# A change to a kernel

A Trainium2 kernel in raw Bass. Each change is traced through the code before it is run; then its result is given, and at the end why.

## The inputs

From the reference program:

~~~python
D_MODEL = 1024
BATCH = 1
SEQ = 256
DEPTH = 2
CHUNK = 64
Q_BLOCK = 128
HEAD_DIM = 64
N_GROUP_HEADS = 4
N_GROUPS = 4
D_MIX = N_GROUPS * N_GROUP_HEADS * HEAD_DIM
EPS = 1e-6
A_HEADS = N_GROUP_HEADS
A_Q_LORA = 192
A_KV_LORA = 128
A_NOPE = 64
A_ROPE = 32
A_V = HEAD_DIM
ROPE_BASE = 10000.0
B_HEADS = N_GROUP_HEADS
B_HALF = HEAD_DIM // 2
B_V = HEAD_DIM
C_HEADS = N_GROUP_HEADS
C_PREV_CHUNKS = 8
C_REL_CLIP = 128
D_HEADS = N_GROUP_HEADS
D_KV_HEADS = 2
D_WINDOW = 128
D_PREV_CHUNKS = D_WINDOW // CHUNK - 1
T5_BUCKETS = 32
T5_MAX_DIST = 128
T5_HEADS = B_HEADS + D_HEADS
PEER_HEADS = 8
PEER_N_KEYS = 128
PEER_EXPERTS = PEER_N_KEYS * PEER_N_KEYS
PEER_D_KEY = 256
PEER_TOPK = 16
PEER_BLOCK = 128
A_COLS = A_Q_LORA + A_KV_LORA + A_ROPE
B_COLS = 3 * B_HEADS * HEAD_DIM
C_COLS = 3 * C_HEADS * HEAD_DIM
D_COLS = D_HEADS * HEAD_DIM + 2 * D_KV_HEADS * HEAD_DIM
P_IN = A_COLS + B_COLS + C_COLS + D_COLS
kernel_name = "hybrid_parallel_heads_peer_encoder"
def setup_inputs(seed: int = 0) -> dict:
    key = jax.random.key(seed)
    ks = jax.random.split(key, 24)
    def nrm(k, shape, scale):
        return jax.random.normal(k, shape, F32) * scale
    def gain(k, shape):
        return 1.0 + 0.02 * jax.random.normal(k, shape, F32)
    return {
        "x": nrm(ks[0], (BATCH, SEQ, D_MODEL), 1.0),
        "norm_mix": gain(ks[1], (DEPTH, D_MODEL)),
        "w_in": nrm(ks[2], (DEPTH, D_MODEL, P_IN), D_MODEL ** -0.5),
        "mla_q_norm": gain(ks[3], (DEPTH, A_Q_LORA)),
        "mla_kv_norm": gain(ks[4], (DEPTH, A_KV_LORA)),
        "w_uq": nrm(ks[5], (DEPTH, A_Q_LORA, A_HEADS * (A_NOPE + A_ROPE)), A_Q_LORA ** -0.5),
        "w_ukv": nrm(ks[6], (DEPTH, A_KV_LORA, A_HEADS * (A_NOPE + A_V)), A_KV_LORA ** -0.5),
        "qkn_a": gain(ks[7], (DEPTH, 2, A_NOPE + A_ROPE)),
        "qkn_b": gain(ks[8], (DEPTH, 2, B_HALF)),
        "diff_lambda": nrm(ks[9], (DEPTH, 4, B_HALF), 0.1),
        "qkn_c": gain(ks[10], (DEPTH, 2, HEAD_DIM)),
        "relpos_c": nrm(ks[11], (DEPTH, C_HEADS, 2 * C_REL_CLIP + 1), 0.1),
        "qkn_d": gain(ks[12], (DEPTH, 2, HEAD_DIM)),
        "sinks_d": nrm(ks[13], (DEPTH, D_HEADS), 0.5),
        "t5_bias": nrm(ks[14], (T5_BUCKETS, T5_HEADS), 0.1),
        "norm_out": gain(ks[15], (DEPTH, D_MIX)),
        "w_out": nrm(ks[16], (DEPTH, D_MIX, D_MODEL), D_MIX ** -0.5),
        "norm_ffn": gain(ks[17], (DEPTH, D_MODEL)),
        "peer_wq": nrm(ks[18], (DEPTH, D_MODEL, PEER_HEADS * PEER_D_KEY), D_MODEL ** -0.5),
        "peer_keys": nrm(ks[19], (DEPTH, PEER_HEADS, 2, PEER_N_KEYS, PEER_D_KEY // 2), (PEER_D_KEY // 2) ** -0.5),
        "peer_u": nrm(ks[20], (DEPTH, PEER_EXPERTS, D_MODEL), D_MODEL ** -0.5),
        "peer_v": nrm(ks[21], (DEPTH, PEER_EXPERTS, D_MODEL), PEER_HEADS ** -0.5),
    }
def setup_inputs(seed=0):
    import zlib
    import numpy as np
    out = dict(_drawn_inputs(seed))
    spreads = {}
    factors = {'mla_q_norm': 3.414, 'qkn_b': 2.897, 'qkn_d': 3.008, 'sinks_d': 64.0}
    for name, (base, spread) in spreads.items():
        noise = np.random.default_rng([zlib.crc32(name.encode()), seed]).standard_normal(out[name].shape)
        drawn = base * np.exp(spread * noise) if base else spread * noise
        out[name] = __import__('jax').numpy.asarray(drawn.astype(out[name].dtype))
    for name, factor in factors.items():
        out[name] = (out[name] * factor).astype(out[name].dtype)
    return out
~~~

## The kernel

This version passes the check below. Parts that the changes do not touch are left out, as marked.

~~~python
from contextlib import ExitStack
import math
import numpy as np
import concourse.bass as bass
from concourse import mybir
F32 = mybir.dt.float32
F32R = mybir.dt.float32r
U32 = mybir.dt.uint32
F16 = mybir.dt.float16
ALU = mybir.AluOpType
ACT = mybir.ActivationFunctionType
X = mybir.AxisListType.X
P = 128
D = 1024
SEQ = 256
# ... lines 16 to 30 left out
PH, NK, TOPK, DK = 8, 128, 16, 128
NSEG = PH * 2
OCT = 8
NO = NK // OCT
NS = 96
DT = SEQ - NS
NPK = PH * TOPK
NR = NPK * NS // P
NH = P - NS
GT = 4
NG4 = DT // GT
NB = 2 * NG4
NA = NK - NB
QA = NA // OCT
EARLY_DOTS = 24
# ... lines 46 to 127 left out
def over(ap, axis, n):
    a = ap.unsqueeze(axis)
    shape = list(a.shape)
    shape[axis] = n
    return a.broadcast_to(shape)
def build(nc, t, out):
    ctx = ExitStack()
    with ctx:
        ctx.enter_context(nc.allow_non_contiguous_dma(reason="gains laid one to a partition"))
        def sb(name, shape, dt=F32):
# ... lines 138 to 148 left out
        grid = sb("grid", [P, 32 * D])
        ident, iota = sb("ident", [P, P]), sb("iota", [P, P])
        rope = sb("rope", [P, 2, NT, 16])
        rowmask, ones = sb("rowmask", [P, 16]), sb("ones", [P, 1])
# ... lines 153 to 164 left out
        wkt = rows_sb[:, 0:SEQ]
# ... lines 166 to 171 left out
        lists = sb("lists", [P, 4, NT * PH * TOPK])
# ... lines 173 to 176 left out
        ikt, jkt, nwkt = (sb(name, [P, SEQ]) for name in ("ikt", "jkt", "nwkt"))
        dots, acts, amount = (sb(name, [P, NR]) for name in ("dots", "acts", "amount"))
        ps = ctx.enter_context(nc.psum_tensor("ps", [P, 8, 512], F32))
# ... lines 180 to 205 left out
        late = part(NA * DT, NB * DT).rearrange("p (a n) -> p a n", n=OCT * DT)
# ... lines 207 to 213 left out
        cqt = nat[:, 0, 0:3 * SEQ].rearrange("p (u t) -> p u t", u=3)
        keyt = ab[:, :].rearrange("p (s k) -> p s k", s=NSEG)
        vt, itf, iti = (part(c, NT * NSEG * TOPK).rearrange("p (n k) -> p n k", k=TOPK) for c in (31744, 32256, 22528))
# ... lines 217 to 219 left out
        pos = ikt[:, :].bitcast(U32).rearrange("p (c k) -> p c k", k=TOPK)
        iota_ps = ps[:, 2, 0:P]
        stat = [ps[:, 3, 384 + 32 * i:416 + 32 * i].rearrange("p (t n) -> p t n", t=NT) for i in range(3)]
        own, helpers = slice(0, NS), slice(NS, P)
        xf = part(NK * DT, KD * DT).rearrange("p (k t) -> p k t", k=KD)
        gelus = part(NK * DT + KD * DT, 4 * DT).rearrange("p (b t) -> p b t", b=4)
        yt = part(23296, KD * SEQ).rearrange("p (k t) -> p k t", k=KD)
        xs, acc = part(25344, D), part(26368, D)
        def y_pair(j):
            return ps[:, YBANKS[j], :].rearrange("p (k t) -> p k t", k=2)[:, :, 0:DT]
        gath = [gath_a[:, b, :] for b in range(4)] + [part(27392 + b * D, D) for b in range(4)]
        gain_row = gath[7][own, :]
# ... lines 232 to 246 left out
        def square_x(tt, half):
            c = slice(half * 512, half * 512 + 512)
            return nc.scalar.activation(junk[:, tt, c], x[:, tt, c], ACT.Square, accum_out=sx[:, half, tt:tt + 1])
        names = {}
        def S(name):
            if name not in names:
                names[name] = sem(name)
            return names[name]
        ld_bias, ld_up, ld_wout, rms_ready = (S(n) for n in ("ld_bias", "ld_up", "ld_wout", "rms_ready"))
        ld_wq = [S(f"ld_wq{c}") for c in range(4)]
        nat_in = [S(f"nat_in{s}") for s in range(OCT)]
        gath_in = [S(f"gath_in{b}") for b in range(OCT)]
        dve_chain = S("dve_chain")
        (xsq_done, xn_ready, xt_done, w_high, w_rest, w_used, h_ready, hsq_ready, sq_used, gqm_ready, hn_ready, rs_used, kr_ready,
         cqt_done, cqt_ready, up_done, up_copied, qka_ready, tr_done, q_evicted, k_evicted,
         sc_done, sc_read, negmax_ready, probs_ready, pt_done, pt_ready, pv_done, o_ready, osq_ready, heads_ready,
         ht_done, x_ready, fh_ready, fl_ready, qp_done, qst_ready, ks_done, sraw_ready,
# ... lines 264 to 270 stand in the diff
            "ht_done x_ready fh_ready fl_ready qp_done qst_ready ks_done sraw_ready "
# ... lines 272 to 290 stand in the diff
                 "wq_rest gain_in"),
                (24, "fh_ready fl_ready"),
                (32, "ld_up"),
                (NG4, "hots_ready hota_act gate_done"),
                (NG4 + 2, "gated"),
                (64, "w_high w_rest w_used"),
                (NB, "gelu_used"),
                ((GT - 1) * NG4, "dist_ready"),
                (NK, "prod_done act_stored y_done"),
                (2 * NR, "gath_used"),
                (32 * NR // OCT, " ".join(f"gath_in{b}" for b in range(OCT))),
                (32 * NO, " ".join(f"nat_in{s}" for s in range(OCT)))):
            for which_ in which.split():
# ... lines 304 to 327 left out
        class Chain:
            def __init__(self, eng, s):
                self.eng, self.s, self.n = eng, s, 0
            def step(self, ins):
                ins.then_inc(self.s, 1)
                self.n = self.n + 1
                self.eng.wait_ge(self.s, self.n)
            def did(self, ins):
                ins.then_inc(self.s, 1)
                self.n = self.n + 1
            def before(self):
                self.eng.wait_ge(self.s, self.n)
        def loop(eng, lo, hi, body):
            with eng.Fori(lo, hi) as q:
                body(q)
# ... lines 343 to 362 left out
        with nc.Block() as block:
            @block.sync
            def _(sp):
                for l in range(DEPTH):
# ... lines 367 to 392 left out
                    else:
                        sp.wait_ge(y_done, past[y_done])
# ... lines 395 to 399 left out
                    if l:
                        sp.wait_ge(gath_used, past[gath_used])
# ... lines 402 to 405 left out
                    sp.wait_ge(heads0_ready, past[heads0_ready] + 2)
# ... lines 407 to 418 left out
                    for s in range(OCT):
                        if s == 4:
                            sp.wait_ge(qp_done, past[qp_done] + NSEG)
# ... lines 422 to 429 left out
                    def fetch_oct_v(q):
                        for s in range(OCT):
                            sp.wait_ge(y_done, past[y_done] + q * OCT + (s + 1 - OCT))
                            fetch_v(q, s)
                    if l == DEPTH - 1:
                        loop(sp, 1, NO, fetch_oct_v)
                        for half in range(2):
                            c = slice(half * 512, half * 512 + 512)
# ... lines 438 to 443 left out
                    else:
                        load_small(l + 1)
                        parts_left = list(WIN_PARTS)
                        for q in range(1, NO):
                            for s in range(OCT):
                                sp.wait_ge(y_done, past[y_done] + q * OCT + (s + 1 - OCT))
                                fetch_v(q, s)
                                freed = (q * OCT + s + 1 - OCT) * DT
                                for w in parts_left:
                                    if 4096 + w[2] <= freed or 4096 + w[2] - CHUNKS[w[0]][1] >= NK * DT:
# ... lines 454 to 456 left out
                        sp.wait_ge(y_done, past[y_done] + NK)
# ... lines 458 to 460 left out
            def _(pool):
                for l in range(DEPTH):
                    past = earlier(l)
                    if l:
                        pool.wait_ge(y_done, past[y_done])
                    for n, (src, w) in enumerate(pieces):
                        if n == NPI + 4:
                            pool.wait_ge(rs0_ready, past[rs0_ready] + 1)
                            for hs in (slice(0, 8), slice(8, HEADS)):
                                nc.gpsimd.tensor_tensor(oall[:, 0, hs, :], oall[:, 0, hs, :], over(rs[:, 0, hs], 2, HD), ALU.mult).then_inc(heads0_ready, 1)
                        pool.wait_ge(w_high, past[w_high] + n + 1)
                        nc.gpsimd.tensor_tensor(wl4[:, n % 4, 0:w], src, wh4[:, n % 4, 0:w].bitcast(F32), ALU.subtract).then_inc(w_rest, 1)
                    pool.wait_ge(xn_ready, past[xn_ready] + 2 * NT)
                    for s in range(NSEG):
                        if s >= 2:
                            pool.wait_ge(qp_done, past[qp_done] + s - 1)
                        pool.wait_ge(wq_high, past[wq_high] + s + 1)
                        nc.gpsimd.tensor_tensor(wl[:, s % 2, :].rearrange("p (k c) -> p k c", k=KD), wq_seg(s),
                                                wh[:, s % 2, :].bitcast(F32).rearrange("p (k c) -> p k c", k=KD),
# ... lines 480 to 498 stand in the diff
                    past = earlier(l)
                    def tr(dst, src):
                        return nc.tensor.transpose(dst, src, ident[:, :])
                    def mm(dst, a, b, first, last):
                        return nc.tensor.matmul(dst, a, b, start=first, stop=last)
                    if l == 0:
                        pe.wait_ge(s_ident, 16)
                    def turn_input(tt, k, src, done, last=NT - 1):
                        c = k % 2 * SEQ + tt * P
# ... lines 508 to 521 left out
                    def piece(n, banks, k, c0=0, fresh=0):
# ... lines 523 to 526 left out
                        for i, (a_, w_) in enumerate(((fh, wh4), (fh, wl4), (fl, wh4))):
# ... lines 528 to 531 left out
                            for tt in range(NT):
                                tk = slice(tt * P, (tt + 1) * P)
                                ins = mm(ps[:, banks[tt], c0:c0 + w], a_[:, k, tk], w_[:, n % 4, 0:w], k == 0 and i == 0, k == KORDER[-1] and i == 2)
                        ins.then_inc(w_used, 1)
                    def project(c, lo=0, hi=KD):
                        if c >= 2 and lo == 0:
                            pe.wait_ge(h_ready, past[h_ready] + (2 * c - 2 if c < NWC - 1 else 2 * c))
                        if c == 3:
                            pe.wait_ge(up_copied, past[up_copied] + NT)
                        for n in range(lo, hi):
                            piece(c * KD + n, [in_bank(c, tt) for tt in range(NT)], KORDER[n], in_col(c), n + 1 if c == 0 else 0)
                    def turn_compressed():
                        pe.wait_ge(hn_ready, past[hn_ready] + 1)
                        for tt in range(NT):
                            for u, (c, n) in enumerate(((0, AQK), (AQK, AQK), (Q_LORA, KV_LORA))):
                                ins = tr(ps[0:n, u // 2, (u % 2) * SEQ + tt * P:(u % 2) * SEQ + tt * P + P], h[:, tt, c:c + n])
                        ins.then_inc(cqt_done, 1)
                    def up_project():
                        pe.wait_ge(cqt_ready, past[cqt_ready] + 1)
                        pe.wait_ge(ld_up, past[ld_up] + 32)
                        for tt in range(NT):
# ... lines 553 to 557 left out
                            mm(ps[:, 2 + 4 * tt, 0:384], cqt[0:AQK, 1, tk], wuq[:, 1, :], False, True).then_inc(up_done, 1)
# ... lines 559 to 673 left out
                    def rest_seg(s):
                        pe.wait_ge(wq_rest, past[wq_rest] + s + 1)
                        for k in range(KD):
                            ins = mm(ps[:, 4 + s % 2, 0:SEQ], wl[:, s % 2, k * DK:(k + 1) * DK], fh[:, k, :], False, k == KD - 1)
                        ins.then_inc(qp_done, 1)
# ... lines 679 to 689 left out
                    for s in range(2, NSEG):
# ... lines 691 to 697 left out
                    key_scores(NSEG - 1)
                    def product(q, s):
                        pe.wait_ge(nat_in[s], past[nat_in[s]] + q * 16 + 16)
                        if not isinstance(q, int) or q * OCT + s >= 4:
                            pe.wait_ge(act_stored, past[act_stored] + q * OCT + (s - 3))
                        for k in range(KD):
                            ins = mm(ps[:, UBANKS[s % 4], 0:DT], slots[s][:, k * P:(k + 1) * P], xf[:, k, :], k == 0, k == KD - 1)
                        ins.then_inc(prod_done, 1)
                    def turn_lists():
                        pe.wait_ge(lists_ready, past[lists_ready] + 1)
                        for n, src in enumerate((ik, jk, best)):
                            for tt in range(NT):
                                ins = tr(ps[:, 6 + n // 2, (n % 2) * SEQ + tt * P:(n % 2) * SEQ + tt * P + P],
                                         src[:, tt * 8:tt * 8 + 8, :].rearrange("p n k -> p (n k)"))
                        ins.then_inc(lists_t, 1)
# ... lines 713 to 720 left out
                    def early_oct(q):
                        for s in range(OCT):
                            product(q, s)
                    def late_oct(q):
                        for s in range(OCT):
                            product(q, s)
                            if s % 2 == 0:
# ... lines 728 to 735 stand in the diff
                    def block_v(q, s):
                        pe.wait_ge(nat_in[s], past[nat_in[s]] + q * 16 + 16 * (NO + 1))
                        first, last = isinstance(q, int) and q + s == 0, isinstance(q, int) and q * OCT + s == NK - 1
                        for k in range(KD):
                            ins = mm(block_y(k), slots[s][:, k * P:(k + 1) * P], at(grid8, q, s), first and k % 2 == 0, last and k % 2 == 1)
                            if last and k % 2 and k < KD - 1:
                                ins.then_inc(y_chunk, 1)
                        ins.then_inc(y_done, 1)
                    pe.wait_ge(gated, past[gated] + NG4 + 2)
                    pe.wait_ge(act_stored, past[act_stored] + NK - 2)
                    for s in range(OCT):
                        if s == 1:
                            pe.wait_ge(gelu_used, past[gelu_used] + NB)
                        block_v(0, s)
                    def oct_v(q):
                        for s in range(OCT):
# ... lines 752 to 758 stand in the diff
                            pe.wait_ge(turned_by, past[turned_by] + k // 4 + 1)
                        for tt in range(NT):
                            ins = tr(ps[:, 4 + k // 4 * 2 + tt, k % 4 * P:k % 4 * P + P], yt[:, k, tt * P:tt * P + P])
                        if k % 4 == 3:
                            ins.then_inc(y_turned, 1)
            @block.scalar
            def _(act):
                for l in range(DEPTH):
# ... lines 767 to 778 left out
                    def evict(n):
# ... lines 780 to 784 left out
                        if nw:
                            if n >= 2:
                                act.wait_ge(sq_used, past[sq_used] + n - 1)
                            A(hsq[:, n % 2, 0:nw], src[:, 0:nw], ACT.Square, scale=rsx[:, tt, :]).then_inc(hsq_ready, 1)
                        A(h[:, tt, a:a + w], src, ACT.Copy, scale=rsx[:, tt, :]).then_inc(h_ready, 1)
# ... lines 790 to 793 left out
                    def evict_units(g, part_=None):
                        bank = UBANK[g]
                        act.wait_ge(tr_done, past[tr_done] + UORDER.index(g) + 1)
                        if g in outs:
                            for qu, u in outs[g] if part_ is None else outs[g][4 * part_:4 * part_ + 4]:
                                ins = A(qt[:, qu, :], ps[:, bank, u * SEQ:(u + 1) * SEQ], ACT.Copy, scale=gqm[:, qu:qu + 1])
                        else:
                            dst = qt[0:AQK, 16 + 2 * (g - 6):18 + 2 * (g - 6), :] if g < 8 else kt[0:AQK, 5 + 2 * (g - 8):7 + 2 * (g - 8), :]
                            ins = A(dst.rearrange("p u t -> p (u t)"), ps[0:AQK, bank, :], ACT.Copy)
                        if part_ != 0:
                            ins.then_inc(q_evicted, 1)
                    def turn_y(chunks):
                        for j in (0, 2):
                            act.wait_ge(y_chunk, chunks + j + 1)
                            A(yt[:, 2 * j:2 * j + 2, NS:], y_pair(j), ACT.Copy).then_inc(yt_act, 1)
                    def high_input(u, lo=0, hi=KD):
                        act.wait_ge(pre_small[l], 16)
                        done, before = ((xt_done, 0), (ht_done, 0), (xt_done, 4))[u]
                        for n in range(lo, hi):
# ... lines 813 to 816 left out
                            A(fh[:, k, :], src, ACT.Copy, scale=gain[:, u, k:k + 1]).then_inc(fh_ready, 1)
                    def high_pieces(a, b):
                        for n in range(a, b):
# ... lines 820 to 828 left out
                            A(wh4[:, n % 4, 0:w], src, ACT.Copy).then_inc(w_high, 1)
                    def up_copy(tt):
                        act.wait_ge(up_done, past[up_done] + tt + 1)
# ... lines 832 to 834 left out
                        A(va[:, tt, :].rearrange("p (h d) -> p h d", h=4), kv[:, :, NOPE:], ACT.Copy).then_inc(up_copied, 1)
                    if l:
                        act.wait_ge(y_done, past[y_done] - 3)
# ... lines 838 to 851 left out
                    act.wait_ge(lam_ready, past[lam_ready] + 1)
                    A(lamt[:, 2:4], lamt[:, 0:2], ACT.Exp).then_inc(lam_ready, 1)
# ... lines 854 to 891 left out
                    def turned(g):
# ... lines 893 to 895 left out
                        A(pt[g % 2], ps[:, 3 + g % 3, :], ACT.Copy).then_inc(pt_ready, 1)
                    def root_of(src, dst, n):
                        act.wait_ge(mean_ready, past[mean_ready] + n)
                        A(dst, src, ACT.Sqrt).then_inc(root_ready, 1)
# ... lines 900 to 922 left out
                    def high_q(s):
# ... lines 924 to 927 left out
                        if s >= 2:
                            act.wait_ge(qp_done, past[qp_done] + s - 1)
                        A(wh[:, s % 2, :].rearrange("p (k c) -> p k c", k=KD), wq_seg(s), ACT.Copy).then_inc(wq_high, 1)
# ... lines 931 to 935 left out
                    def raw_scores(s):
                        act.wait_ge(ks_done, past[ks_done] + s + 1)
                        A(sraw[:, :, s, :], ps[:, 6 + s % 2, 0:SEQ].rearrange("p (t k) -> p t k", t=NT), ACT.Copy).then_inc(sraw_ready, 1)
                    for s in range(NSEG):
                        act.wait_ge(qp_done, past[qp_done] + s + 1)
                        if s >= 2:
                            act.wait_ge(ks_done, past[ks_done] + s - 1)
                        A(qst[:, s % 2, :], ps[:, 4 + s % 2, 0:SEQ], ACT.Copy)
                        A(qsst[:, s % 2, :], ps[:, 4 + s % 2, 0:SEQ], ACT.Square).then_inc(qst_ready, 1)
                        if s + 2 < NSEG:
# ... lines 946 to 948 left out
                    raw_scores(NSEG - 1)
                    def gelu(q, s):
                        act.wait_ge(prod_done, past[prod_done] + q * OCT + (s + 1))
                        A(at(grid8, q, s), ps[:, UBANKS[s % 4], 0:DT], ACT.Gelu_apprx_tanh).then_inc(act_stored, 1)
                    def late_gelu(q, s):
# ... lines 954 to 956 left out
                        A(gelus[:, s % 4, :], ps[:, UBANKS[s % 4], 0:DT], ACT.Gelu_apprx_tanh).then_inc(act_stored, 1)
                    def hot_i(g, s):
                        for k in range(1, GT):
                            A(hota[:, s % 2, k, :], iota[:, :], ACT.Abs, bias=of_token(ikt, g, s, k), scale=-1.0).then_inc(dist_ready, 1)
                        act.wait_ge(dist_ready, past[dist_ready] + g * (4 * (GT - 1)) + (s + 1) * (GT - 1))
                        for k in range(1, GT):
                            ins = A(hota[:, s % 2, k, :], hota[:, s % 2, k, :], ACT.Relu, bias=of_token(wkt, g, s, k), scale=of_token(nwkt, g, s, k))
                        ins.then_inc(hota_act, 1)
                    def next_hot(g, s):
                        act.wait_ge(gate_done, past[gate_done] + g * 4 + (s + 1))
                        hot_i(g + (s + 2) // 4, (s + 2) % 4)
                    def early_oct(q):
                        for s in range(OCT):
                            gelu(q, s)
                    def late_oct(q):
                        for s in range(OCT):
                            late_gelu(q, s)
# ... lines 974 to 996 stand in the diff
                    act.wait_ge(gath_used, past[gath_used] + NR)
                    A(acts[:, :], dots[:, :], ACT.Gelu_apprx_tanh).then_inc(acts_ready, 1)
                    if l == DEPTH - 1:
                        turn_y(past[y_chunk])
            @block.vector
            def _(dve):
                ch = Chain(dve, dve_chain)
                for l in range(DEPTH):
                    past = earlier(l)
                    v = nc.vector
                    if l == 0:
                        v.memset(ones[:, :], 1.0)
                    def mean_part(i, o, a, b, scale, to=None):
                        c = (slice(None), slice(o, o + a), b)
# ... lines 1011 to 1015 left out
                        if scale is None:
                            ch.step(v.tensor_tensor(m, ss[c], over(invn[:, b], 1, a), ALU.mult))
                            ch.step(v.tensor_scalar(m, m, EPS, None, ALU.add))
                        else:
                            ch.step(v.tensor_scalar(m, ss[c], scale, EPS, ALU.mult, ALU.add))
                        ch.step(v.tensor_scalar(u, m.bitcast(U32), 1, None, ALU.logical_shift_right))
                        v.tensor_scalar(m, m, -0.5, None, ALU.mult)
                        ch.step(v.tensor_scalar(y.bitcast(U32), u, -1.0, float(0x5f3759df), ALU.mult, ALU.add))
                    def mean_by_root(c, scale, n):
                        m, mh, r, y, y2 = ms[c], mhalf[c], rs[c], root[c], root2[c]
                        v.tensor_scalar(m, ss[c], scale, EPS, ALU.mult, ALU.add).then_inc(mean_ready, 1)
                        dve.wait_ge(mean_ready, past[mean_ready] + n)
                        ch.did(v.tensor_scalar(mh, m, -0.5, None, ALU.mult))
                        dve.wait_ge(root_ready, past[root_ready] + n)
# ... lines 1030 to 1033 left out
                    def mean_ps(w, scales):
                        m, y, u = (a[:, :, 0:w] for a in stat)
                        mh, t_ = ms[:, :, 0:w], root2[:, :, 0:w]
                        for c, (a, b, scale) in enumerate(scales):
                            ins = v.tensor_scalar(m[:, :, a:b], m[:, :, a:b], scale, EPS, ALU.mult, ALU.add)
                        ch.step(ins)
                        ch.step(v.tensor_scalar(u.bitcast(U32), m.bitcast(U32), 1, None, ALU.logical_shift_right))
                        v.tensor_scalar(mh, m, -0.5, None, ALU.mult)
                        ch.step(v.tensor_scalar(y.bitcast(U32), u.bitcast(U32), -1.0, float(0x5f3759df), ALU.mult, ALU.add))
# ... lines 1043 to 1047 left out
                    def normed(dst, tt, half):
                        c = slice(half * 512, half * 512 + 512)
# ... lines 1050 to 1073 left out
                    v.tensor_reduce(lamt[:, 0:2], l2[:, :, 0, :], X, ALU.add).then_inc(lam_ready, 1)
# ... lines 1075 to 1088 left out
                    def norm_chunk(c):
# ... lines 1090 to 1098 left out
                        for tt in range(NT):
# ... lines 1100 to 1104 left out
                            for col, k, w in groups_:
# ... lines 1106 to 1108 left out
                                ins = v.tensor_tensor(hv, hv, over(rs_[:, tt, o:o + k], 2, w), ALU.mult)
# ... lines 1110 to 1119 left out
                    v.tensor_scalar(cqt[:, 2, :], ps[:, 1, 0:SEQ], gcol[:, 2:3], None, ALU.mult).then_inc(cqt_ready, 1)
                    norm_chunk(1)
                    dve.wait_ge(lam_ready, past[lam_ready] + 2)
# ... lines 1123 to 1129 left out
                    for tt in range(NT):
                        v.tensor_copy(qka[:, tt, 4:8, NOPE:], over(h[:, tt, KR0:KR0 + ROPE], 1, 4)).then_inc(kr_ready, 1)
                    dve.wait_ge(kr_ready, past[kr_ready] + NT)
                    dve.wait_ge(up_copied, past[up_copied] + 2)
# ... lines 1134 to 1136 left out
                    for tt in range(NT):
                        ins = v.tensor_tensor(qka[:, tt, :, :], qka[:, tt, :, :], over(rs_[:, tt, :], 2, AQK), ALU.mult)
# ... lines 1139 to 1141 left out
                    for tt in range(NT):
                        qv = qka[:, tt, :, :].rearrange("p (a h) d -> p a h d", a=2)
                        ins = v.tensor_tensor(qv, qv, over(ga[:, :, :], 2, 4), ALU.mult)
# ... lines 1145 to 1148 left out
                    for dst, a, b in ((r[0], x1, cos), (r[1], x2, sin), (r[2], x1, sin), (r[3], x2, cos)):
                        ins = v.tensor_tensor(dst, a, b, ALU.mult)
# ... lines 1151 to 1160 left out
                    def biased(g):
# ... lines 1162 to 1175 left out
                        for i, bv in enumerate(bvs):
                            a, e = i * step * n, (i + 1) * step * n
                            ins = v.scalar_tensor_tensor(out=dst[:, a:e].rearrange("p (h k) -> p h k", k=n), in0=src[:, a:e].rearrange("p (h k) -> p h k", k=n),
# ... lines 1179 to 1189 left out
                    def mixed(g):
# ... lines 1191 to 1205 left out
                        else:
                            h0 = HROW[kind] + ms_[0][3]
                            v.tensor_tensor(oall[:, tt, h0:h0 + m, :], src.rearrange("p (h d) -> p h d", d=HD),
                                            over(rinv[:, b, 0:m], 2, HD), ALU.mult).then_inc(o_ready, 1)
# ... lines 1210 to 1225 left out
                    dve.sem_inc(rs0_ready, 1)
                    for hs in (slice(0, 8), slice(8, HEADS)):
                        v.tensor_tensor(oall[:, 1, hs, :], oall[:, 1, hs, :], over(rs[:, 1, hs], 2, HD), ALU.mult).then_inc(heads_ready, 1)
# ... lines 1229 to 1278 left out
                    def scaled_values():
                        ch.did(v.tensor_copy(itf, iti.bitcast(U32)))
                        v.tensor_tensor(vt, vt, over(rsq[:, :, :].rearrange("p t s -> p (t s)"), 2, TOPK), ALU.mult).then_inc(prepped, 1)
# ... lines 1282 to 1304 left out
                    def decode(g, i):
# ... lines 1306 to 1310 left out
                        if i == 1:
                            ch.did(v.tensor_tensor(scaled, passed, over(delta_s[:, 4 * g:4 * g + 4, :], 2, TOPK), ALU.mult))
                        if i == 2:
                            ch.step(v.tensor_reduce(i_, scaled.rearrange("p c k m -> p (c k) m"), X, ALU.add))
                            ch.did(v.tensor_tensor(rows(ik, g), rows(ik, g), over(keys[:, 4 * g:4 * g + 4, 0, 0], 2, TOPK), ALU.add))
                        if i == 3:
                            ch.did(v.tensor_tensor(scaled.rearrange("p c k m -> p (c k) m"), passed.rearrange("p c k m -> p (c k) m"), over(width_s, 1, 64), ALU.mult))
                        if i == 4:
                            ch.step(v.tensor_reduce(j_, scaled.rearrange("p c k m -> p (c k) m"), X, ALU.add))
                            ch.did(v.tensor_tensor(rest_s, pos_s, j_, ALU.subtract))
                        if i == 5:
                            ch.did(v.tensor_tensor(same_b.rearrange("p c k m -> p (c k) m"), over(rest_s, 2, TOPK), over(iota_s, 1, 64), ALU.is_equal))
                        if i == 6:
                            ch.did(v.tensor_tensor(same_key, same_b, over(key_s[:, 4 * g:4 * g + 4, :], 2, TOPK), ALU.mult))
                        if i == 7:
                            ch.did(v.tensor_reduce(j_, same_key.rearrange("p c k m -> p (c k) m"), X, ALU.add))
                    def routing(n):
                        if n == 0:
                            dve.wait_ge(ks_done, past[ks_done] + NSEG)
                            ch.step(v.tensor_copy(r_ss, ps[:, 0, 0:2 * NSEG].rearrange("p (t s) -> p t s", t=NT)))
# ... lines 1331 to 1337 left out
                        if n in (4, 5):
                            best_keys(NSEG - 1, (n - 4,))
# ... lines 1340 to 1342 left out
                        if n == 7:
                            for a in range(4):
                                ch.did(sums(a, TOPK // (a + 1)))
                        if n == 8:
                            for w, src in ((rank_s, rank[:, 0:TOPK - 1]), (width_s, rank[:, TOPK - 1:]), (iota_s, iota[:, 0:TOPK])):
                                ch.did(v.tensor_copy(w, src))
                            ch.did(v.tensor_copy(key_s, keys[:, :, 1, :]))
                        if n == 9:
                            for a in range(4, 8):
                                ch.did(sums(a, TOPK // (a + 1)))
                            ch.did(v.tensor_tensor(delta_s, keys[:, :, 0, 1:], keys[:, :, 0, 0:TOPK - 1], ALU.subtract))
                            ch.did(v.tensor_tensor(cand[:, :, FIRST[8]:], vals[:, :, 0, 8:], over(vals[:, :, 1, 0], 2, 8), ALU.add))
                        if 10 <= n < 30:
                            best_pairs((n - 10) // 5, (n - 10) % 5)
                        if n == 30:
                            ch.before()
                            ch.step(v.tensor_copy(esum[:, :], best[:, :, 0]))
                            v.tensor_tensor(best[:, :, :], best[:, :, :], over(esum[:, :], 2, TOPK), ALU.subtract).then_inc(best_shift, 1)
                        if 31 <= n < 63:
                            decode((n - 31) // 8, (n - 31) % 8)
                        if n == 63:
                            dve.wait_ge(wexp_ready, past[wexp_ready] + 1)
                            ch.before()
# ... lines 1366 to 1379 stand in the diff
                            v.scalar_tensor_tensor(out=xs[own, :], in0=x[own, 0, :], scalar=rs[own, 0, 0:1], in1=gain_row,
                                                   op0=ALU.mult, op1=ALU.mult).then_inc(picked, 1)
                    jkt4 = jkt[:, NS:].rearrange("p (g s t) -> p g s t", s=4, t=GT)
                    def hots(m):
                        g, s, b = m // 4, m % 4, m % 2
                        v.tensor_tensor(hotb[:, b, :, :], over(iota_ps, 1, GT), over(jkt4[:, g, s, :], 2, P), ALU.is_equal)
                        v.tensor_scalar(hota[:, b, 0, :], iota_ps, of_token(ikt, g, s, 0), of_token(wkt, g, s, 0), ALU.is_equal, ALU.mult).then_inc(hots_ready, 1)
                    def helped(j):
                        if j:
                            dve.wait_ge(gath_used, past[gath_used] + j * NH)
                        ch.step(v.tensor_copy(xs[helpers, :], xs[j * NH:j * NH + NH, :]))
                    def dot(n):
                        if n % NH == 0:
                            helped(n // NH)
                        b = n % OCT
                        dve.wait_ge(gath_in[b], past[gath_in[b]] + 16 * (n // OCT + 1))
                        v.tensor_tensor_reduce(out=gath[b], in0=gath[b], in1=xs, scale=1.0, scalar=0.0,
                                               op0=ALU.mult, op1=ALU.add, accum_out=dots[:, n:n + 1]).then_inc(gath_used, 1)
# ... lines 1398 to 1405 stand in the diff
                    def give_back(j):
                        of = slice(j * NH, j * NH + NH)
                        dve.wait_ge(gath_used, past[gath_used] + NR + (j + 1) * NH)
                        ch.step(v.tensor_copy(xs[of, :], acc[helpers, :]))
                        if j < NS // NH - 1:
                            ch.did(v.memset(acc[helpers, :], 0.0))
                        ch.step(v.tensor_tensor(x[of, 0, :], x[of, 0, :], xs[of, :], ALU.add))
                    def add_row(n):
                        m = NR + n
                        b = m % OCT
                        dve.wait_ge(gath_in[b], past[gath_in[b]] + 16 * (m // OCT + 1))
                        if n == 0:
                            v.tensor_scalar(acc, gath[b], amount[:, 0:1], None, ALU.mult).then_inc(gath_used, 1)
                        else:
                            dve.wait_ge(gath_used, past[gath_used] + m)
                            v.scalar_tensor_tensor(out=acc, in0=gath[b], scalar=amount[:, n:n + 1], in1=acc,
                                                   op0=ALU.mult, op1=ALU.add).then_inc(gath_used, 1)
                        if n % NH == NH - 1:
                            give_back(n // NH)
# ... lines 1425 to 1428 left out
                        v.tensor_tensor(gv, gv, gelus[:, n % 4, :], ALU.mult).then_inc(gelu_used, 1)
                    def times_gates(m):
                        dve.wait_ge(gate_done, past[gate_done] + m + 1)
                        if m:
                            dve.wait_ge(gelu_used, past[gelu_used] + 2 * m)
                        gv = gridt[:, m // 4, m % 4, :, :]
                        v.tensor_tensor(gv, gv, ps[:, 6 + m % 2, :].rearrange("p (k j) -> p j k", k=GT), ALU.mult).then_inc(gated, 1)
# ... lines 1436 to 1456 stand in the diff
                        if m + 2 < NG4:
                            hots(m + 2)
                        for i in range(2):
                            if EARLY_DOTS + 2 * m < NR:
                                dot(EARLY_DOTS + 2 * m + i)
                            times_gelu(NA + 2 * m + i, m + 1)
                    weigh()
# ... lines 1464 to 1470 stand in the diff
                        else:
                            dve.wait_ge(y_done, past[y_done] + NK)
                        v.tensor_copy(yt[:, 2 * j:2 * j + 2, NS:], y_pair(j)).then_inc(yt_dve, 1)
                    for half in range(2):
                        dve.wait_ge(y_turned, past[y_turned] + half + 1)
                        for tt in range(NT):
                            add_to_x(tt, half, 4 + 2 * half + tt).then_inc(x_ready, 1)
# ... lines 1478 to 1480 left out
def kernel(**inputs):
# ... lines 1482 to 1486 left out
    for name, a in laid.items():
        arrays[f"in_{name}"] = a
        aps[name] = nc.dram_tensor(f"in_{name}", a.shape, mybir.dt.from_np(a.dtype), kind="ExternalInput").ap()
    out = nc.dram_tensor("out_0", (1, SEQ, D), F32, kind="ExternalOutput").ap()
# ... lines 1491 to 1493 left out
~~~

## The check

Each version is built for the chip and then run in the instruction-level simulator with its race detector on. The run must end, and the outputs must be finite and agree with the reference within bounds. A version can fail by a data race, a semaphore race, a deadlock, NaN or inf, wrong values, a read of memory that it has not written, or a refusal by the build. The simulator fills memory that was never written with NaN and refuses most reads of bytes that still belong to an earlier tile.

## Change 1, to the kernel above

~~~diff
--- before.py
+++ after.py
@@ -264,7 +264,7 @@
          wq_high, wq_rest, xf_ready, prod_done, act_stored,
          prepped, ones_ready, gelu_used,
          lists_ready, best_shift, wexp_ready, lists_t, listt_ready, hots_ready, dist_ready, hota_act, gate_done, gated,
-         y_done, y_chunk, lam_ready, gain_in, picked, gath_used, acts_ready, yt_act, yt_dve, y_turned, mean_ready, root_ready, rs0_ready, heads0_ready) = (S(n) for n in (
+         y_done, y_chunk, lam_ready, gain_in, picked, gath_used, acts_ready, yt_act, yt_dve, yt_cleared, y_turned, mean_ready, root_ready, rs0_ready, heads0_ready) = (S(n) for n in (
             "xsq_done xn_ready xt_done w_high w_rest w_used h_ready hsq_ready sq_used gqm_ready hn_ready rs_used kr_ready "
             "cqt_done cqt_ready up_done up_copied qka_ready tr_done q_evicted k_evicted "
             "sc_done sc_read negmax_ready probs_ready pt_done pt_ready pv_done o_ready osq_ready heads_ready "
@@ -272,19 +272,20 @@
             "wq_high wq_rest xf_ready prod_done act_stored "
             "prepped ones_ready gelu_used "
             "lists_ready best_shift wexp_ready lists_t listt_ready hots_ready dist_ready hota_act gate_done gated "
-            "y_done y_chunk lam_ready gain_in picked gath_used acts_ready yt_act yt_dve y_turned mean_ready root_ready rs0_ready heads0_ready").split())
+            "y_done y_chunk lam_ready gain_in picked gath_used acts_ready yt_act yt_dve yt_cleared y_turned mean_ready root_ready rs0_ready heads0_ready").split())
         PER_LAYER = {}
         for count, which in (
                 (1, "rms_ready gqm_ready cqt_done cqt_ready qka_ready prepped lists_ready best_shift "
-                 "wexp_ready lists_t listt_ready acts_ready rs0_ready"),
-                (2, "kr_ready up_done up_copied lam_ready picked y_turned mean_ready root_ready "
+                 "wexp_ready lists_t listt_ready acts_ready rs0_ready yt_cleared"),
+                (2, "kr_ready up_done up_copied lam_ready y_turned mean_ready root_ready "
                  "heads_ready heads0_ready yt_act yt_dve"),
                 (3, "osq_ready k_evicted y_chunk"),
                 (4, "xn_ready hn_ready rs_used ht_done"),
                 (7, "q_evicted"),
                 (8, "xsq_done xt_done hsq_ready sq_used x_ready xf_ready"),
                 (10, "tr_done"),
-                (11, "ones_ready"),
+                (NB // OCT, "ones_ready"),
+                (3, "picked"),
                 (12, "h_ready"),
                 (15, "sc_done sc_read negmax_ready probs_ready pt_done pt_ready pv_done o_ready"),
                 (16, "ld_bias ld_wout ld_wq0 ld_wq1 ld_wq2 ld_wq3 qp_done qst_ready ks_done sraw_ready wq_high "
@@ -480,19 +481,18 @@
                                                 ALU.subtract).then_inc(wq_rest, 1)
                     pool.wait_ge(prepped, past[prepped] + 1)
                     nc.gpsimd.dma_start(gain_row, t["ffn_rows"][l]).then_inc(gain_in, 16)
-                    pool.wait_ge(qp_done, past[qp_done] + NSEG)
-                    for n in range(late.shape[1]):
-                        nc.gpsimd.memset(late[:, n, :], 1.0).then_inc(ones_ready, 1)
                     def gather(m):
                         if m >= OCT:
                             pool.wait_ge(gath_used, past[gath_used] + m - OCT + 1)
                         nc.gpsimd.indirect_dma_start(gath[m % OCT], None, u_rows if m < NR else v_rows, bass.IndirectOffsetOnAxis(
-                            ap=lists[:, 3, m % NR:m % NR + 1].bitcast(U32), axis=0)).then_inc(gath_in[m % OCT], 16)
+                            ap=lists[:, 3, NH + m % NR:NH + m % NR + 1].bitcast(U32), axis=0)).then_inc(gath_in[m % OCT], 16)
                     pool.wait_ge(picked, past[picked] + 2)
                     for m in range(2 * NR):
+                        if m == NH:
+                            pool.wait_ge(picked, past[picked] + 3)
                         gather(m)
-                        if m == OCT:
-                            nc.gpsimd.memset(yt[:, :, own], 0.0).then_inc(ones_ready, 1)
+                        if m == NR:
+                            nc.gpsimd.memset(yt[:, :, own], 0.0).then_inc(yt_cleared, 1)
             @block.tensor
             def _(pe):
                 for l in range(DEPTH):
@@ -728,8 +728,10 @@
                                 gates(q - QA, s // 2)
                     early_oct(0)
                     loop(pe, 1, QA - 1, early_oct)
-                    turn_lists()
-                    early_oct(QA - 1)
+                    for s in range(OCT):
+                        if s == 4:
+                            turn_lists()
+                        product(QA - 1, s)
                     loop(pe, QA, NO, late_oct)
                     def block_y(k):
                         return ps[:, YBANKS[k // 2], k % 2 * SEQ:k % 2 * SEQ + DT]
@@ -752,7 +754,7 @@
                             block_v(q, s)
                     loop(pe, 1, NO - 1, oct_v)
                     oct_v(NO - 1)
-                    pe.wait_ge(ones_ready, past[ones_ready] + late.shape[1] + 1)
+                    pe.wait_ge(yt_cleared, past[yt_cleared] + 1)
                     for k in range(KD):
                         if k % 2 == 0:
                             turned_by = (yt_act, yt_dve)[k // 2 % 2]
@@ -974,23 +976,27 @@
                             if s % 2 == 0 and not (isinstance(q, int) and q == NO - 1 and s >= 4):
                                 next_hot(q - QA, s // 2)
                     A(lamt[:, 6:7], ones[:, :], ACT.Gelu_apprx_tanh)
-                    early_oct(0)
-                    early_oct(1)
-                    early_oct(2)
+                    for q in range(QA - 2):
+                        early_oct(q)
                     act.wait_ge(best_shift, past[best_shift] + 1)
                     A(best[:, :, :], best[:, :, :], ACT.Exp).then_inc(wexp_ready, 1)
                     A(lamt[:, 6:7], ones[:, :], ACT.Gelu_apprx_tanh)
-                    loop(act, 3, QA - 1, early_oct)
-                    act.wait_ge(lists_t, past[lists_t] + 1)
-                    A(ikt[:, :], ps[:, 6, 0:SEQ], ACT.Copy)
-                    A(jkt[:, :], ps[:, 6, SEQ:], ACT.Copy)
-                    A(nwkt[:, :], ps[:, 7, 0:SEQ], ACT.Copy, scale=-1.0)
-                    A(wkt[:, :], ps[:, 7, 0:SEQ], ACT.Copy).then_inc(listt_ready, 1)
-                    act.wait_ge(listt_ready, past[listt_ready] + 1)
+                    for s in range(OCT):
+                        gelu(QA - 2, s)
+                        A(late[:, s, :], over(ones[:, 0], 1, OCT * DT), ACT.Copy).then_inc(ones_ready, 1)
                     for s in range(OCT):
                         gelu(QA - 1, s)
-                        if s in (2, 5):
-                            hot_i(0, s // 3)
+                        if s < 2:
+                            A(late[:, OCT + s, :], over(ones[:, 0], 1, OCT * DT), ACT.Copy).then_inc(ones_ready, 1)
+                        if s == 3:
+                            act.wait_ge(lists_t, past[lists_t] + 1)
+                            A(ikt[:, :], ps[:, 6, 0:SEQ], ACT.Copy)
+                            A(jkt[:, :], ps[:, 6, SEQ:], ACT.Copy)
+                            A(nwkt[:, :], ps[:, 7, 0:SEQ], ACT.Copy, scale=-1.0)
+                            A(wkt[:, :], ps[:, 7, 0:SEQ], ACT.Copy).then_inc(listt_ready, 1)
+                            act.wait_ge(listt_ready, past[listt_ready] + 1)
+                        if s in (5, 7):
+                            hot_i(0, (s - 5) // 2)
                     late_oct(QA)
                     loop(act, QA + 1, NO - 1, late_oct)
                     late_oct(NO - 1)
@@ -1366,14 +1372,18 @@
                             ch.step(v.tensor_reduce(esum[:, :], best[:, :, :], X, ALU.add))
                             ch.step(v.reciprocal(esum[:, :], esum[:, :]))
                             v.tensor_tensor(best[:, :, :], best[:, :, :], over(esum[:, :], 2, TOPK), ALU.mult).then_inc(lists_ready, 1)
-                        if n == 64:
-                            mine = slice(0, NPK)
+                        if n in (64, 66):
+                            mine = slice(0, NPK // 2) if n == 64 else slice(NPK // 2, NPK)
                             ch.before()
                             ch.step(v.tensor_scalar(lists[own, 3, mine], lists[own, 2, mine], float(NK), float(l * NK * NK), ALU.mult, ALU.add))
                             ch.step(v.tensor_tensor(lists[own, 3, mine], lists[own, 3, mine], lists[own, 1, mine], ALU.add))
-                            ch.step(v.tensor_copy(lists[own, 3, mine].bitcast(U32), lists[own, 3, mine]))
+                            ins = v.tensor_copy(lists[own, 3, mine].bitcast(U32), lists[own, 3, mine])
+                        if n == 66:
+                            ins.then_inc(picked, 1)
+                        if n == 64:
+                            ch.step(ins)
                             for j in range(NS // NH):
-                                ins = v.tensor_copy(lists[helpers, 3, j * NH:j * NH + NH].bitcast(U32), lists[j * NH:j * NH + NH, 3, NR:NPK].bitcast(U32))
+                                ins = v.tensor_copy(lists[helpers, 3, NH + j * NH:NH + j * NH + NH].bitcast(U32), lists[j * NH:j * NH + NH, 3, 0:NH].bitcast(U32))
                             ins.then_inc(picked, 1)
                         if n == 65:
                             dve.wait_ge(gain_in, past[gain_in] + 16)
@@ -1398,8 +1408,8 @@
                     def weigh():
                         ch.before()
                         for j in range(NS // NH):
-                            ch.did(v.tensor_copy(amount[helpers, j * NH:j * NH + NH], lists[j * NH:j * NH + NH, 0, NR:NPK]))
-                        ch.did(v.tensor_copy(amount[own, :], lists[own, 0, 0:NR]))
+                            ch.did(v.tensor_copy(amount[helpers, j * NH:j * NH + NH], lists[j * NH:j * NH + NH, 0, 0:NH]))
+                        ch.did(v.tensor_copy(amount[own, :], lists[own, 0, NH:NPK]))
                         dve.wait_ge(acts_ready, past[acts_ready] + 1)
                         ch.before()
                         ch.step(v.tensor_tensor(amount[:, :], amount[:, :], acts[:, :], ALU.mult))
@@ -1436,21 +1446,26 @@
                     ch.before()
                     dve.sem_inc(gated, 2)
                     ch.did(v.tensor_copy(iota_ps, iota[:, :]))
-                    for n in (*range(20), *range(31, 47), 64, 65, *range(20, 31), *range(47, 63)):
+                    for n in (*range(20), *range(31, 39), 64, 65, *range(39, 47), 66, *range(20, 30)):
                         routing(n)
                     dve.wait_ge(picked, past[picked] + 2)
-                    for n in range(4):
-                        dot(n)
+                    dot(0)
+                    dot(1)
+                    routing(30)
+                    for n in range(47, 63):
+                        routing(n)
+                        if n % 2 == 0:
+                            dot(n // 2 - 22)
                     routing(63)
-                    for n in range(4, EARLY_DOTS // 2 + 2):
+                    for n in range(10, 16):
                         dot(n)
                     ch.before()
                     dve.wait_ge(listt_ready, past[listt_ready] + 1)
                     hots(0)
                     hots(1)
-                    for n in range(EARLY_DOTS // 2 + 2, EARLY_DOTS):
+                    for n in range(16, EARLY_DOTS):
                         dot(n)
-                    dve.wait_ge(ones_ready, past[ones_ready] + late.shape[1])
+                    dve.wait_ge(ones_ready, past[ones_ready] + NB // OCT)
                     dve.wait_ge(act_stored, past[act_stored] + NA)
                     for m in range(NG4):
                         times_gates(m)
@@ -1464,7 +1479,7 @@
                     for n in range(NR):
                         add_row(n)
                     ch.step(v.tensor_tensor(x[own, 0, :], x[own, 0, :], acc[own, :], ALU.add))
-                    dve.wait_ge(ones_ready, past[ones_ready] + late.shape[1] + 1)
+                    dve.wait_ge(yt_cleared, past[yt_cleared] + 1)
                     for j in (1, 3):
                         if j == 1:
                             dve.wait_ge(y_chunk, past[y_chunk] + j + 1)
~~~

### Trace

1. Hunks, in order.
 - Semaphores: `yt_cleared` added (1 per layer), `ones_ready` 11 to NB//OCT, `picked` 2 to 3.
 - Pool: the `qp_done` wait and the memsets of `late` go; gather index column becomes `NH + m % NR`; a wait for picked 3 at m == NH; the `yt` memset moves from m == OCT to m == NR.
 - PE: `turn_lists` moves inside oct QA-1; the final wait names `yt_cleared`.
 - ACT: oct split altered, ten Copy instructions fill `late`, list eviction moves to after s == 3, `hot_i` to s 5 and 7.
 - DVE: routing 64 split into 64 and 66, helper columns shifted, `weigh` columns swapped, routing and dots interleaved, waits renamed.

2. Constants: NS=96, DT=160, NPK=128, NR=96, NH=32, NG4=40, NB=80, NA=48, QA=6, NO=16. `late` has 80*160/1280 = 10 slices, so NB//OCT = 10 equals the ten ACT increments (8 in oct 4, 2 in oct 5). DVE waits for 10. ACT is now the only incrementer of `ones_ready` and Pool the only one of `yt_cleared`. `picked` is raised by 64, 65 and 66, all DVE, in that order: 3 per layer, as declared.

3. Do the shifted columns still name the right rows? Helper column 32+32j+k holds token 32j+p, pick k, from `lists[j * NH:j * NH + NH, 3, 0:NH]`. Gather m reads column 32+m, so `dots[helpers, 32j+k]` is pick k, and `helped(j)` loads token 32j+p into `xs`. `weigh` takes `lists[..., 0, 0:NH]` at `amount[helpers, j * NH...]`: the same pairs. Own rows use columns 32..127 in gather and in `lists[own, 0, NH:NPK]`. Each of the 128 picks is taken exactly once.

4. Are indices ready when gathered? Decode g handles four of the 16 (tile, head) rows, 64 columns; g=0 is n=31..38, g=1 is n=39..46. Routing 64 after 38 forms own columns 0:64 and all helper columns 32:128. Gathers m=0..31 read columns 32..63. Gathers m=32..95 read 64..127, written by 66 after 46, behind `picked` 3. While DVE writes own 64:128 in 66, at most gathers 0..7 are issued (m=8 needs a dot), reading columns 32..39. Disjoint bytes. Whether hidden decode lines use list row 3 as scratch is not printed; the printed lines of decode write rows of ik and jk and named scratch.

5. Routing 66 ends with `ins.then_inc(picked, 1)` and no chain step. Later DVE code reads row 0, not row 3, so nothing on DVE needs it. Routing 64 does `ch.step(ins)` before the helper copies, which closes the same-engine read-after-write that the Trainium skill's Vector page warns of.

6. Is every routing index still run? 0..19, 31..38, 64, 65, 39..46, 66, 20..29, 30, 47..62, 63: all 67, with groups 0 and 1 of `best_pairs` before decode 0 and 1, groups 2 and 3 before 47..62, and 30 after all best pairs. Dots: 0, 1; then n=48 gives 2, n=62 gives 9; then 10..15, 16..23; the loop goes on from 24 and ends at 95 (m=35). None is repeated or skipped.

7. Can early dots spoil routing scratch? `gath[4..7]` lie at 27392..31488. Formerly gathers 0..7 could land while 20..30 and 47..62 ran, and `xs[own]` was already live then, so those buffers must be clear of that scratch. `helped(0)` now writes `xs[helpers]` in the same columns, 25344..26368. `dots` is its own tensor. With `gath_used` at 1 the refill of `gath[0]` touches the same bytes only after the dot.

8. The `yt` memset: formerly gather(8) waited for dot 0, and dot 0 stood after routing 62. Left there, it would now run amid decode. At m == NR gather(96) has waited for gath_used 89, so dot 88 is past and all routing with it. `yt` spans 23296..25344; ACT and DVE write columns NS on, the memset 0:NS. PE and DVE wait `yt_cleared`; Pool reaches it without needing either wait. The next layer's w_in parts end at 4096+8*2400 = 23296, below `yt`.

9. Removed Pool wait on qp_done 16: what did it guard? The memsets of `late` (7680..20480) over old wq bytes. ACT writes them now. ACT waits `qp_done + s + 1` through s=15, which follows `rest_seg` and thus Pool's last `wq_rest`; ACT's own wq reads raise `wq_high`, which Pool waits for before `wq_rest`. Gathers still follow `picked`, itself behind ks_done 16. The old memsets ran beside the routing that follows `prepped` with no other guard, so the scratch of that routing could not lie there.

10. The Copy operand: `over(ones[:, 0], 1, OCT * DT)` is [128] unsqueezed to [128,1], broadcast to [128,1280], matching `late[:, s, :]`. An SBUF fp32 read with step 0 and SBUF fp32 write; the free size is well within ScalarE's limit. `ones` comes from the l == 0 memset and ACT already read it in the Gelu lines just above. The early gelus write 0..7680, so no overlap. DVE touches `late` only after the `ones_ready` wait.

11. ACT count: octs 0..3, 4, 5 give 48 gelus, as `NA` needs. Does moving `turn_lists` deadlock? PE issues products 40..43, then waits lists_ready. DVE's 63 needs wexp_ready, which ACT gives after 32 gelus and best_shift; routing 30 needs only dots 0 and 1, served by Pool. ACT stops after gelu(5,3), product 43, which precedes the turn. Product 44 waits act_stored 41, already reached. No cycle.

12. PSUM: the turn writes banks 6 and 7, while products use UBANKS (list not printed). Gates use `6 + m % 2` during late products with no printed wait against them, so UBANKS would exclude 6 and 7. ACT reads both banks after `lists_t`; gates follow `hots_ready`, which follows `listt_ready`. `pos` shares `ikt`; ACT overwrites it only after lists_ready, past the last decode.

13. `hot_i(0, (s - 5) // 2)` gives 0 and 1, after the `listt_ready` wait at s == 3; order and counts of `dist_ready` and `hota_act` are unchanged. `next_hot` comes later, in `late_oct`.

14. Weighing: no fault follows from the printed lines. The riskiest access is ACT's fill of `late`, closed by ACT's wait on qp_done through 16 and DVE's `ones_ready` wait; next is the split index list, closed by `picked` 3 at m == NH. Residual risk is in unseen decode scratch. The forecast is a pass.

Verdict before the run: it passes the check (chance of passing: 83 in 100).

### Result

The version passed the check. It also gave the right result on a Trainium2 chip.

## Why change 1 passed

A near version failed with a data race:

~~~text
RaceCondition: Single-core race (core 0)
WRITE(grid) without proper synchronization with prior op WRITE(grid) which is Pool instruction #98, but this WRITE is only synchronized with Pool instructions through #87.
Prior Instruction I-881 :  PL Memset out=[dt.float32@grid_set+23296:[[32768, 128], [256, 8], [1, 96]]] mode=Const constant=0  update:S[yt_cleared]++1
Current Instruction I-10260 : DVE TensorTensor wait:S[dve_chain]>=384 out=[dt.float16@grid_set+46592:[[65536, 128], [1, 960]]] in=[dt.float16@grid_set+52864:[[65536, 128], [1, 64], [0, 15]], dt.float16@grid_set+52736:[[65536, 128], [0, 64], [1, 15]]] op=AluOpType.is_ge  update:S[dve_chain]++1
~~~

From that version to this one:

~~~diff
--- before.py
+++ after.py
@@ -492,5 +492,5 @@
                             pool.wait_ge(picked, past[picked] + 3)
                         gather(m)
-                        if m == OCT:
+                        if m == NR:
                             nc.gpsimd.memset(yt[:, :, own], 0.0).then_inc(yt_cleared, 1)
             @block.tensor
~~~

The change moves dots 0 to 8 ahead of the last decode step, routing 62: `dot(0)` and `dot(1)` now run before `for n in range(47, 63):`. Each dot raises `gath_used`, which is what lets Pool advance through its gathers. In the near version the memset of `yt` stood at `if m == OCT:`. Gather 8 waits only for gath_used 1, which is dot 0, so Pool could clear `yt` while DVE was still routing.

The message shows the clash. The Memset with `update:S[yt_cleared]++1` writes from fp32 offset 23296. The DVE `is_ge` writes 960 fp16 values from 46592, which is fp32 23296 to 23776, inside `yt`. With 64 by 15 operands, it is likely decode's comparison; that line is left out.

The passing version has `if m == NR:`. Gather 96 first waits for `past[gath_used] + m - OCT + 1`, that is 89, so dot 88 is done. Dots from 10 on stand after `routing(63)`, so on DVE all decode lies before that increment. The memset still precedes its readers through `yt_cleared`. In the kernel before the change, `m == OCT` was safe because dot 0 came after routing 62. The deciding rule comes from the message: two writes by different engines to the same bytes of `grid` need a semaphore path between them.

The trace in hindsight. Step 8 decided it: it saw that dot 0 used to follow routing 62, that a memset left at m == OCT "would now run amid decode", and that gather 96 waits for gath_used 89. The near version's message confirms this hazard. Step 14 named the fill of `late` as the riskiest access; the near run points instead to the `yt` memset closed in step 8. Step 12 rested on the unprinted `UBANKS`. Steps 4 and 7 rested on decode scratch that is only partly printed, and step 9 inferred its placing from the earlier kernel's pass. The simulator pass settles those doubts for the checker in this version. The chip run gave the right result, which does not by itself prove every ordering.

To carry over. When consumers move earlier and their increments pace another engine's queue, recheck each write placed by that pacing, here a memset after a given gather, against scratch sharing its bytes that is still in use.
